# A change to a kernel

A Trainium2 kernel in raw Bass. Each change is traced through the code before it is run; then its result is given, and at the end why.

## The inputs

From the reference program:

~~~python
D_MODEL = 1024
BATCH = 1
SEQ = 512
DEPTH = 2
MEM_LEN = 256
DA_HEADS = 8
DA_HEAD_DIM = 64
DA_V_DIM = 2 * DA_HEAD_DIM
DA_WIDTH = DA_HEADS * DA_V_DIM
QK_WIDTH = DA_HEADS * 2 * DA_HEAD_DIM
LAMBDA_INIT_SCALE = 0.1
CONV_WIDTH = 512
CONV_K = 3
MEM_HEADS = 4
MEM_HEAD_DIM = 128
MEM_WIDTH = MEM_HEADS * MEM_HEAD_DIM
N_BRANCH = 3
ROPE_THETA = 10000.0
Q_BLOCK = 128
N_EXPERTS = 16
N_GROUPS = 4
EXPERTS_PER_GROUP = N_EXPERTS // N_GROUPS
TOP_K = 2
D_FF_EXPERT = 512
EXPERT_BLOCK = 128
LN_EPS = 1e-5
RMS_EPS = 1e-5
DEEPNORM_ALPHA = (2 * DEPTH) ** 0.25
DEEPNORM_BETA = (8 * DEPTH) ** -0.25
IN_SIZES = (QK_WIDTH, QK_WIDTH, DA_WIDTH, CONV_WIDTH, CONV_WIDTH, CONV_WIDTH, MEM_WIDTH, N_BRANCH * D_MODEL)
IN_COLS = sum(IN_SIZES)
IN_SPLITS = tuple(sum(IN_SIZES[:i + 1]) for i in range(len(IN_SIZES) - 1))
DEPTH_2 = 1
RWKV_WIDTH = D_MODEL // 2
RWKV_HEAD = 64
RWKV_HEADS = RWKV_WIDTH // RWKV_HEAD
DECAY_RANK = 64
AAA_RANK = 64
GATE_RANK = 128
LNX_EPS = 64e-5
def setup_inputs(seed=0):
    out = dict(first_inputs(seed))
    for name, value in second_inputs(seed + 1).items():
        if name != "x":
            out[name + "_2"] = value
    return out
def setup_inputs(seed=0):
    import zlib
    import numpy as np
    out = dict(_drawn_inputs(seed))
    spreads = {}
    factors = {'lambda_q1': 5.809,
     'lambda_q2': 4.24,
     'lambda_k2': 4.194,
     'diff_subln_g': 8.0,
     'router_bias': 6.678,
     'b_gate_2': 8.0,
     'rwkv_w2_2': 8.0,
     'rwkv_lnx_b_2': 4.518,
     's5_a_re_2': 200.0,
     's5_b_glu_2': 8.0,
     'ffn_conv_b_2': 3.472,
     's5_a_im_2': 34.576,
     's5_b_re_2': 47.888,
     's5_b_im_2': 47.624,
     's5_c_re_2': 47.864,
     's5_c_im_2': 48.096,
     's5_log_step_2': 37.2}
    for name, (base, spread) in spreads.items():
        noise = np.random.default_rng([zlib.crc32(name.encode()), seed]).standard_normal(out[name].shape)
        drawn = base * np.exp(spread * noise) if base else spread * noise
        out[name] = __import__('jax').numpy.asarray(drawn.astype(out[name].dtype))
    for name, factor in factors.items():
        out[name] = (out[name] * factor).astype(out[name].dtype)
    return out
~~~

## The kernel

This version passes the check below. Parts that the changes do not touch are left out, as marked.

~~~python
from contextlib import ExitStack, nullcontext
import math
import numpy as np
import concourse.bass as bass
from concourse import mybir
F32 = mybir.dt.float32
I32 = mybir.dt.int32
ALU = mybir.AluOpType
ACT = mybir.ActivationFunctionType
AX = mybir.AxisListType.X
P = 128
SEQ = 512
D = 1024
KT = D // P
TT = SEQ // P
# ... lines 16 to 24 left out
N_OVER = (SEQ * 2) // P - 1
# ... lines 26 to 36 left out
def constants():
    i = np.arange(P)
    chunk = i // 32
    same = chunk[:, None] == chunk[None, :]
    tables = {
        "ident": np.eye(P),
        "ones": np.ones((P, P)),
        "ones_over_d": np.full((P, P), 1.0 / D),
        "head_ones": (i[:, None] // 64 == i[None, :] // 64),
        "causal": np.where(i[None, :] <= i[:, None], 0.0, -1e30),
# ... lines 47 to 51 left out
    c = np.stack([tables[n] for n in CONST_NAMES], 1).astype(np.float32)
    t = np.arange(SEQ)
    rows = np.stack([np.broadcast_to(t % 32 != 0, (P, SEQ)), np.broadcast_to(t, (P, SEQ))], 1)
    inv_freq = (10000.0 ** (-np.arange(0, 64, 2) / 64)).astype(np.float32)
    small = np.zeros((P, 64), np.float32)
    small[:, 0] = inv_freq[i % 32]
    small[:, 1:17] = 16 - np.arange(16)
    small[:, 17:21] = 4 - np.arange(4)
    small[:, 24:24 + N_OVER] = np.arange(N_OVER) * P
    small[:, 48:64] = np.arange(E_N) * P
    small[:, 21] = np.where(i % 64 < 32, -1.0, 1.0)
    small[:, 22], small[:, 23] = LN_EPS, 1e-6
    return c, rows.astype(np.float32), small
INV_FREQ, EXPERT_KEY, GROUP_KEY, HALF_SIGN = slice(0, 1), slice(1, 17), slice(17, 21), slice(21, 22)
LAYER_EPS, CHANNEL_EPS = slice(22, 23), slice(23, 24)
OVER_START, HOME_SLOT = slice(24, 24 + N_OVER), slice(48, 64)
# ... lines 68 to 132 left out
S5_STREAM = [("s5_work", 0, 0), ("s5_mats", 0, 0)] + [("s5_tables", 0, _c) for _c in range(4)]
# ... lines 134 to 152 left out
def place_stream(names):
    slot, earlier, filled, kept = [], [], [], {}
    last, total, turn = [None] * (RING + 3), [0] * (RING + 3), 0
    for i, n in enumerate(names):
# ... lines 157 to 169 left out
        total[turn] += 0 if unfilled(n) else 32 if n[0] == "s5_mats" else 16
# ... lines 171 to 180 left out
    def plan(self, key, bank=None):
# ... lines 182 to 190 left out
    def full_sem(self, key):
        return self.full[self.of[key][0]]
    def made(self, key):
        b, n = self.of[key]
        return self.full[b], n + 1
    def free_sem(self, key):
        return self.free[self.of[key][0]]
    def read_done(self, key):
        b, n = self.of[key]
        return self.free[b], n + 1
class Tally:
    def __init__(self, sem):
        self.sem, self.base, self.made = sem, 0, 0
    def up(self):
        self.made += 1
        return self.sem
    def at(self, n):
        return self.sem, self.base + n
    def last(self):
        return self.sem, self.made
class Machine:
    def __init__(self, nc, ctx, dram):
        self.nc, self.ctx, self.dram = nc, ctx, dram
        sb, sem = self.sb, self.sem
        self.const = sb("const", [P, len(CONST_NAMES), P])
        self.small = sb("small", [P, 64])
        self.par = sb("par", [P, PARAMS.total])
        self.wr = sb("wr", [P, KT, E_N])
        self.XT = sb("XT", [P, KT, SEQ])
        self.memT = sb("memT", [P, KT, MEM])
        self.rotary = sb("rotary", [P, 2, SEQ])
        self.cos, self.sin = self.rotary[:, 0, :], self.rotary[:, 1, :]
        self.B = [sb(f"B{i}", [P, KT, SEQ]) for i in range(6)]
        self.tmp = sb("tmp", [P, 4, SEQ])
        self.T = [self.tmp[:, i, :] for i in range(4)]
        self.v = sb("vecs", [P, 64])
        self.v2 = sb("chunk_ends", [P, 64])
        self.rt = sb("rt", [P, SEQ])
        self.s5 = sb("s5_columns", [P, 3, 16])
        self.ring = [sb(f"ring{i}", [P, 4096]) for i in range(RING)]
        self.ring += [self.B[i][:, :, :].rearrange("p a b -> p (a b)") for i in (0, 4, 5)]
        ps = [ctx.enter_context(nc.psum_tensor(f"bank{i}", [P, 512], F32)) for i in range(8)]
        self.banks = Banks(ps, [sem(f"bank_full{i}") for i in range(8)], [sem(f"bank_free{i}") for i in range(8)])
        self.ring_full = [sem(f"ring_full{i}") for i in range(RING + 3)]
        self.tallies = {}
        self.table_inputs, self.loaded, self.stored = sem("table_inputs"), sem("loaded"), sem("stored")
        self.x_loaded, self.lambdas_loaded, self.memory_loaded = sem("x_loaded"), sem("lambdas_loaded"), sem("memory_loaded")
# ... lines 238 to 243 stand in the diff
        self.index = {n: i for i, n in enumerate(self.stream)}
        self.slot_at, self.earlier, self.filled = place_stream(self.stream)
        self.issued = 0
        self.last_uses = {}
        self.routed = set()
    def sb(self, name, shape, dt=F32):
        return self.ctx.enter_context(self.nc.sbuf_tensor(name, shape, dt))
    def sem(self, name):
        return self.ctx.enter_context(self.nc.semaphore(name))
    def c(self, name):
        return self.const[:, CONST_NAMES.index(name), :]
    def p(self, name, i=None):
        a, b = PARAMS.at[name]
        return self.par[:, a:b] if i is None else self.par[:, a + i:a + i + 1]
    def tally(self, name):
        if name not in self.tallies:
            self.tallies[name] = Tally(self.sem(name))
        return self.tallies[name]
    def landed(self, name):
        i = self.index[name]
        return self.ring_full[self.slot_at[i]], self.filled[i]
    def slot_of(self, name):
        return self.ring[self.slot_at[self.index[name]]]
    def slot_vacant(self, name):
        return self.last_uses[self.earlier[self.index[name]]]
    def last_use(self, name, key):
        b, use = self.banks.of[key]
        self.last_uses[self.index[name]] = (self.banks.full[b], use + 1)
    def issue_weights(self, block):
        @block.sync
        def _(sp):
            static = {n: i for i, n in enumerate(static_names())}
            while self.issued < len(self.stream):
                i = self.issued
                name = self.stream[i]
                kind, l, n = name
                if i == 1:
                    sp.wait_ge(self.ring_full[0], 16)
                    sp.wait_ge(self.x_loaded, 16)
                    for dst, src in ((self.const[:, :, :], self.dram["consts"]), (self.par[:, :], self.dram["params"]),
                                     (self.rt[:, 3 * P:4 * P], self.dram["consts"][:, CONST_NAMES.index("causal"), :])):
                        sp.dma_start(dst, src).then_inc(self.loaded, 16)
                        self.load_n += 16
                if kind in EXPERT_PART and n >= E_N and l not in self.routed:
                    break
                if self.earlier[i] is not None:
                    if self.earlier[i] not in self.last_uses:
# ... lines 291 to 303 left out
                elif kind == "s5_mats":
# ... lines 305 to 359 left out
def reduce_angle(m, dve, ang, k):
# ... lines 361 to 364 left out
    for part in (TWO_PI_1, TWO_PI_2, TWO_PI_3):
        dve.scalar_tensor_tensor(ang[:, :], k[:, :], -part, ang[:, :], ALU.mult, ALU.add).then_inc(m.tally("dve_step").up(), 1)
# ... lines 367 to 372 left out
    bank = m.banks.bank(key)
# ... lines 374 to 382 left out
HALF = SEQ // 2
LO, HI = slice(0, HALF), slice(HALF, SEQ)
# ... lines 385 to 392 left out
class SevenProducts:
    def __init__(self, m, x, token_sums):
        self.m, self.bk, self.x, self.T = m, m.banks, x, token_sums
# ... lines 396 to 407 left out
    def w(self, n, p, k):
        return quarter(self.m.slot_of(self.names[n])[:, :].rearrange("p (k c) -> p k c", c=SEQ), k, p)
# ... lines 410 to 419 left out
    def sum_weights(self, pool, n):
        m, made, w, s = self.m, self.m.tally("weight_sums"), lambda p, k: self.w(n, p, k), lambda q: self.s(n, q)
        pool.wait_ge(*m.landed(self.names[n]))
# ... lines 423 to 430 left out
    def multiply(self, pe, n, tokens_left=False, pause=None):
        m, bk, T, x = self.m, self.bk, self.T, lambda k, h: quarter(self.x, k, h)
        name = self.names[n]
        weights, tokens = m.tally("weight_sums"), m.tally("token_sums")
        def product(kind, w, t, i, start):
            out, part = self.out(kind, n, i), slice(i * P, (i + 1) * P)
            for k in range(4):
                left, right = (t[:, k, part], w[:, k, :]) if tokens_left else (w[:, k, part], t[:, k, :])
# ... lines 439 to 476 left out
        pe.wait_ge(*m.landed(name))
# ... lines 478 to 512 left out
        m, bk = self.m, self.bk
# ... lines 514 to 536 left out
    def finished(self, eng, n, p, i):
        if p == 0:
            eng.wait_ge(*self.bk.read_done(self.key("z", n, i)))
            eng.wait_ge(*self.bk.read_done(self.key("w", n, i)))
        else:
            eng.wait_ge(*self.m.tally("corner").at(2 * n + i + 1))
            eng.wait_ge(*self.bk.read_done(self.key("x", n, i)))
# ... lines 544 to 547 left out
def qkv(m, l):
    bk = m.banks
    raw = [m.B[3], m.B[4]]
    out = [m.B[0], m.B[1]]
    seven = SevenProducts(m, m.XT, blocks(m.B[5][:, 0:4, :], m.B[5][:, 4:8, :]))
# ... lines 553 to 556 left out
    with m.stage() as block:
# ... lines 558 to 567 left out
        def _(act):
            def exchange(n, c):
                seven.finished(act, n, c // 2, c % 2)
                src, dst = raw[n // 2][:, 4 * (n % 2) + c, :], out[n // 2][:, 4 * (n % 2) + c, :]
                for to, fro in ((0, 32), (32, 0), (64, 96), (96, 64)):
                    ins = act.activation(dst[to:to + 32, :], src[fro:fro + 32, :], ACT.Copy)
                ins.then_inc(m.tally("exchanged").up(), 1)
            for n in range(6):
                for c, part in enumerate((seven.keep_first, seven.keep_fifth, seven.keep_sixth, seven.last_quarter)):
                    if 0 < n < 5 and c == 3:
                        exchange(n - 1, 3)
                    part(act, n, copy_to(dest(n)))
# ... lines 580 to 633 left out
    bk = m.banks
# ... lines 635 to 781 left out
def attention(m, l):
# ... lines 783 to 786 left out
    def score(h, qb, c):
        rows = slice(64 * c, 64 * c + 64)
# ... lines 789 to 793 left out
def conv_and_memory_inputs(m, l):
    bk = m.banks
# ... lines 796 to 800 left out
    seven = SevenProducts(m, m.XT, blocks(m.B[2][:, 4:8, :], m.tmp[:, :, :]))
    place = lambda n: within(lambda c: dest[4 * n + c])
    with m.stage() as block:
# ... lines 804 to 810 left out
        def _(pe):
# ... lines 812 to 820 left out
            pe.wait_ge(*m.landed(("mem_kv", l, 0)))
# ... lines 822 to 829 left out
            pe.wait_ge(*m.landed(("mem_kv", l, 1)))
# ... lines 831 to 861 left out
        def _(dve):
# ... lines 863 to 885 left out
            for n in (1, 2):
                for i in range(2):
                    seven.finished(dve, n, 0, i)
                    seven.finished(dve, n, 1, i)
            seven.finished(dve, 0, 1, 1)
            for j in range(CT):
# ... lines 892 to 897 left out
                dve.scalar_tensor_tensor(y[:, 1:SEQ], zt[:, 0:SEQ - 1], w(1), y[:, 1:SEQ], ALU.mult, ALU.add).then_inc(m.tally("dve_step").up(), 1)
                dve.wait_ge(*m.tally("dve_step").last())
                dve.scalar_tensor_tensor(y[:, 2:SEQ], zt[:, 0:SEQ - 2], w(0), y[:, 2:SEQ], ALU.mult, ALU.add).then_inc(m.tally("dve_step").up(), 1)
# ... lines 901 to 918 left out
class S5Tables:
# ... lines 920 to 932 left out
    def angles(self, dve):
# ... lines 934 to 948 left out
        for part in (TWO_PI_1, TWO_PI_2, TWO_PI_3):
            dve.scalar_tensor_tensor(t2, k, -part, t2, ALU.mult, ALU.add).then_inc(step.up(), 1)
# ... lines 951 to 959 left out
    def constants(self, dve):
# ... lines 961 to 997 left out
        part = [self.cnew[:, 512 * i:512 * i + 512].rearrange("p (s c) -> p s c", c=32) for i in range(3)]
        dve.tensor_tensor(part[0], self.cfull[:, 0], wide(cfr), ALU.mult)
        dve.tensor_tensor(self.scratch, self.cfull[:, 1], wide(cfi), ALU.mult).then_inc(step.up(), 1)
        dve.wait_ge(*step.last())
        dve.tensor_tensor(part[0], part[0], self.scratch, ALU.subtract).then_inc(step.up(), 1)
        dve.wait_ge(*step.last())
        dve.tensor_scalar(part[1], part[0], -1.0, None, ALU.mult)
        dve.tensor_tensor(part[2], self.cfull[:, 0], wide(cfi), ALU.mult)
        dve.tensor_tensor(self.scratch, self.cfull[:, 1], wide(cfr), ALU.mult).then_inc(step.up(), 1)
        dve.wait_ge(*step.last())
        dve.scalar_tensor_tensor(part[2], part[2], -1.0, self.scratch, ALU.mult, ALU.subtract).then_inc(m.tally("s5_matrix").up(), 1)
# ... lines 1009 to 1052 left out
def merge(m, l):
    bk = m.banks
# ... lines 1055 to 1059 left out
    seven = SevenProducts(m, m.XT, blocks(m.B[5][:, 0:4, :], m.B[5][:, 4:8, :]))
    place = within(lambda c: sig[:, c, :])
    with m.stage() as block:
# ... lines 1063 to 1067 left out
        def _(pe):
            for n in range(6):
                seven.multiply(pe, n)
                for b, j in jobs[4 * n:4 * n + 4]:
                    if b == 0:
                        w = ("br_attn", l, j // 4)
                        pe.wait_ge(*m.landed(w))
# ... lines 1075 to 1077 left out
                    else:
                        w = (("br_conv", "br_mem")[b - 1], l, 0)
                        pe.wait_ge(*m.landed(w))
# ... lines 1081 to 1084 left out
        def _(act):
            for n in range(6):
                if n:
                    act.wait_ge(*bk.read_done(("branch", l, *jobs[4 * n - 1])))
                for part in (seven.keep_first, seven.keep_fifth, seven.keep_sixth):
                    part(act, n, copy_to(place))
# ... lines 1091 to 1094 left out
                for c in (2, 3, 0, 1):
                    seven.finished(act, n, c // 2, c % 2)
# ... lines 1097 to 1135 left out
        def _(pool):
# ... lines 1137 to 1149 left out
            for sem in m.tables_stored:
                pool.wait_ge(sem, 8 * 16)
        m.issue_weights(block)
def out_projection(m, l):
    seven = SevenProducts(m, m.B[0], blocks(m.B[2][:, 0:4, :], m.B[2][:, 4:8, :]))
# ... lines 1155 to 1158 left out
    with m.stage() as block:
# ... lines 1160 to 1170 left out
        def _(dve):
            seven.sum_tokens(dve)
            for n in range(2):
                for part in (seven.keep_first, seven.keep_fifth, seven.keep_sixth):
                    part(dve, n, with_input(n))
# ... lines 1176 to 1178 left out
def norm_and_route(m, l):
    bk = m.banks
    R = m.B[5]
    at = [0]
    def area(*shape):
        n = int(np.prod(shape))
# ... lines 1185 to 1200 left out
    router_gain, router_shift, logitT = area(KT, E_N), area(E_N), area(SEQ)
# ... lines 1202 to 1214 left out
    with m.stage() as block:
# ... lines 1216 to 1284 left out
        def _(pool):
# ... lines 1286 to 1291 left out
            for i in range(2):
                for q in range(TT):
# ... lines 1294 to 1296 left out
                    pool.indirect_dma_start(m.dram["slots_x"], bass.IndirectOffsetOnAxis(ap=m.slot[:, i, q:q + 1], axis=0),
# ... lines 1298 to 1430 left out
def experts(m, l):
    bk = m.banks
# ... lines 1433 to 1444 left out
    with m.stage() as block:
# ... lines 1446 to 1456 left out
        def _(pe):
# ... lines 1458 to 1488 left out
            def gate_and_up(q):
# ... lines 1490 to 1492 left out
                for what, kind in (("g", "gate"), ("u", "up")):
                    pe.wait_ge(*m.landed((kind, l, n)))
# ... lines 1495 to 1505 left out
            def down(q):
                n = order[q]
                pe.wait_ge(*m.landed(("down", l, n)))
# ... lines 1509 to 1512 left out
                with if_used(pe, n, used.get(n)):
                    for i in range(2):
                        bank = bk.bank(("y", l, q, i))
                        cols = slice(i * 512, (i + 1) * 512)
# ... lines 1517 to 1623 left out
def combine_and_norm(m, l):
    bk = m.banks
# ... lines 1626 to 1629 left out
    with m.stage() as block:
# ... lines 1631 to 1635 left out
        def _(pool):
            for q in range(TT):
                for i in range(2):
                    pool.indirect_dma_start(g[i][:, q, :], None, m.dram["slots_y"],
                                            bass.IndirectOffsetOnAxis(ap=m.slot[:, i, q:q + 1], axis=0)).then_inc(m.gathered[q], 16)
# ... lines 1641 to 1708 left out
    bk = m.banks
# ... lines 1710 to 1758 left out
                act.dma_start(dst, src).then_inc(m.loaded, 16)
                m.load_n += 16
            act.dma_start(m.dram["x_kept"], m.XT[:, :, :]).then_inc(m.stored, 16)
            m.store_n += 16
        @block.vector
        def _(dve):
            dve.tensor_tensor(m.eye, m.c("ident")[:, 0:64], m.c("ident")[:, 64:P], ALU.add)
        m.issue_weights(block)
PROJECTED = [12, 13, 14, 15, 16, 17, 4, 5, 6, 7, 0, 1, 2, 3, 8, 9, 10, 11]
SHIFTED = [j for j in PROJECTED if j < 14]
RW_BANKS, BU_BANKS, SY_BANK = (0, 1, 2, 3, 7), (4, 5), 6
DECAY = math.exp(-0.5)
def mixer(m):
    bk = m.banks
    h = lambda k: m.B[0][:, k, :]
    dest = [m.B[1][:, j, :] for j in range(8)] + [m.B[2][:, j, :] for j in range(6)]
    r, k, v = m.B[1][:, 0:4, :], m.B[1][:, 4:8, :], m.B[2][:, 0:4, :]
    low, gd = m.B[2][:, 4, :], m.B[2][:, 5, :]
    u, decay = m.B[3][:, 0:4, :], m.B[3][:, 4:8, :]
    a, g = m.B[4][:, 0:4, :], m.B[4][:, 4:8, :]
    kk, bonus = m.B[5][:, 0:4, :], m.B[5][:, 4:8, :]
    square, pinv = m.XT[:, 0:4, :], m.XT[:, 4:8, :]
    raw, diff = [m.tmp[:, i, :] for i in range(4)] + [m.XT[:, 4 + i, :] for i in range(4)], [m.rotary[:, i, :] for i in range(2)]
    seven = SevenProducts(m, m.B[0], blocks(m.B[5][:, 0:4, :], m.B[5][:, 4:8, :]))
    parts = [("in2", 0, q) for q in (3, 1, 0, 2)]
    raw_of = lambda n, c: raw[4 * (n % 2) + c]
    place = lambda n: within(lambda c: u[:, c - 2, :] if n == 0 and c >= 2 else raw_of(n, c))
    keep, norm, rstd = m.v[:, 8:12], m.v[:, 16:48], m.v[:, 48:56]
    head_cols = m.c("head_ones")[:, 0:P:64]
    tok = lambda t: slice(t * P, (t + 1) * P)
    rows = lambda par: slice(64 * par, 64 * par + 64)
    hcol = lambda par, ct: slice(ct * P + 64 * par, ct * P + 64 * par + 64)
    heads = [(par, ct) for ct in range(4) for par in range(2)]
    fold = lambda t: t.rearrange("p (c t) -> p c t", t=P)
    A, Bh, Kh, Rh = kk, a, k, r
    pair = lambda b, i: b[:, i:i + 2, :].rearrange("p a (c t) -> p a c t", t=P)
    tokB, tokK, tokV = [m.B[0][:, 0, :], m.tmp[:, 3, :]], [m.B[0][:, 1, :], m.rt[:, :]], [m.B[0][:, 2, :], m.B[0][:, 3, :]]
    M, MT, TTr = pair(m.B[0], 4), pair(m.B[0], 6), pair(m.XT, 0)
    MkT, W1, U = pair(m.XT, 2), pair(m.XT, 4), pair(m.XT, 6)
    NbT, NkT = [pair(m.B[2], 4), pair(m.B[2], 6)], [pair(m.B[3], 4), pair(m.B[3], 6)]
    gt = m.tmp[:, 0:2, :].rearrange("p a (c k) -> p (a c) k", k=64).rearrange("p (s c) k -> p s c k", c=4)
    Rt = fold(m.tmp[:, 2, :])
    yt, ysq = m.rotary[:, 0, :], m.rotary[:, 1, :]
    state = lambda n: m.state[:, (n + 7) % 8]
    grams = {"L": (A, Bh), "LT": (Bh, A), "MkT": (Kh, A), "NbT": (Bh, Rh), "NkT": (Kh, Rh)}
    work = m.slot_of(("s5_work", 0, 0))
    mats = m.slot_of(("s5_mats", 0, 0))
    work_tiles = [work[:, i * SEQ:(i + 1) * SEQ] for i in range(8)] + [mats[:, 2560 + i * SEQ:2560 + (i + 1) * SEQ] for i in range(2)]
# ... lines 1807 to 1812 stand in the diff
    glu = m.B[4][:, 0:4, :]
    n_s = 16
    with m.stage() as block:
        for n in range(4):
            seven.chunk(parts[n])
            if n == 0:
                for j in (16, 17):
                    bk.plan(("p2", j), 6 + j % 2)
        for j in range(CT):
            for i, w in enumerate("wag"):
                bk.plan(("rate", w, j), (6, 7, 0, 1, 2, 3, 4, 5)[(3 * j + i) % 8])
        turn = [0]
        def plan(*key):
            bk.plan(key, RW_BANKS[turn[0] % len(RW_BANKS)])
            turn[0] += 1
        plan("kn")
        for j in range(CT):
            plan("bo", j)
        for j in range(CT):
            plan("kb", j)
        for tg in range(TT + 1):
            if tg < TT:
                for name in "ABKV":
                    plan("tok", tg, name)
                for name in ("LT", "L"):
                    for par in range(2):
                        plan(name, tg, par)
            for rnd in range(5):
                if tg < TT:
                    for par in range(2):
                        if rnd < 4:
                            plan("sq", tg, rnd, par)
                        if rnd < 3:
                            plan("sqT", tg, rnd, par)
                        if rnd > 0:
                            plan("tt", tg, rnd, par)
                if tg > 0 and rnd < 4:
                    plan("s", tg - 1, rnd)
                if tg < TT and rnd < 3:
                    for par in range(2):
                        plan(("MkT", "NbT", "NkT")[rnd], tg, par)
                if tg < TT and rnd == 3:
                    plan("mv", tg)
            if tg > 0:
                plan("y", tg - 1)
            if tg < TT:
                for par in range(2):
                    plan("u", tg, par)
                plan("rt", tg)
                for i in range(2):
                    plan("G", tg, i)
                for i in range(2):
                    plan("H", tg, i)
            if tg > 0:
                plan("gm", tg - 1)
                plan("gv", tg - 1)
                plan("gb", tg - 1)
        for s in range(n_s):
            for p in range(2):
                bk.plan(("bu", s, p), BU_BANKS[p])
        for c in range(4):
            bk.plan(("sy", c), SY_BANK)
        for j in range(CT):
            bk.plan(("glu", j), (4, 5)[j % 2])
        @block.tensor
        def _(pe):
# ... lines 1879 to 1885 stand in the diff
                                seven.finished(pe, 0, 1, i)
                            for j in (16, 17):
                                pe.wait_ge(*bk.read_done(("p2", j)))
# ... lines 1889 to 1895 stand in the diff
                        if s % 4 == 3:
                            pe.wait_ge(*bk.vacant(("sy", (s - 2) // 4)))
                        for i in range(2):
                            for o in (s - 3, s - 2):
                                part = slice(32 * (o % 4), 32 * (o % 4) + 32)
                                vr, vi, p1, p2 = s5_buffers(o)
                                ins = pe.matmul(bk.bank(("sy", o // 4))[part, :], cmat[:, 2 * i, o, :], vr if i else p1, start=i == 0, stop=i == 1)
                        ins.then_inc(bk.full_sem(("sy", o // 4)) if o % 4 == 3 else m.tally("s5_outputs").up(), 1)
                    yield
            track = s5()
            def feed():
                next(track, None)
            for n in range(4):
                seven.multiply(pe, n)
                if n == 0:
                    name = ("in2", 0, 4)
                    pe.wait_ge(*m.landed(name))
                    for j in (16, 17):
                        project(m, pe, ("p2", j), by512(m.slot_of(name)), j % 4, KT, h)
                    m.last_use(name, ("p2", 17))
            pe.wait_ge(m.loaded, m.load_n)
            pe.wait_ge(*m.tally("rank_values").at(2))
            for j in range(CT):
                cols = slice(j * P, (j + 1) * P)
                for w, wt, x in (("w", m.lora[0:64, 0, cols], low[0:64, :]), ("a", m.lora[64:128, 0, cols], low[64:128, :]),
                                 ("g", m.lora[:, 1, cols], gd)):
                    pe.wait_ge(*bk.vacant(("rate", w, j)))
                    bank = bk.bank(("rate", w, j))
                    pe.matmul(bank[:, :], wt, x, start=True, stop=True).then_inc(bk.full_sem(("rate", w, j)), 1)
            feed()
            pe.wait_ge(*m.tally("key_squares").at(4))
            pe.wait_ge(*bk.vacant(("kn",)))
            bank = bk.bank(("kn",))
            for t in range(TT):
                for j in range(CT):
                    at = 8 * t + 2 * j
                    ins = pe.matmul(bank[:, at:at + 2], square[:, j, tok(t)], head_cols, start=True, stop=True)
            ins.then_inc(bk.full_sem(("kn",)), 1)
            for j in range(CT):
                pe.wait_ge(*m.tally("bonus_products").at(j + 1))
                pe.wait_ge(*bk.vacant(("bo", j)))
                bank = bk.bank(("bo", j))
                pe.matmul(bank[:, :], m.c("head_ones"), bonus[:, j, :], start=True, stop=True).then_inc(bk.full_sem(("bo", j)), 1)
            feed()
            pe.wait_ge(*m.tally("inverse_norms").at(1))
            for j in range(CT):
                pe.wait_ge(*bk.vacant(("kb", j)))
# ... lines 1943 to 2036 left out
            for tg in range(TT + 1):
# ... lines 2038 to 2070 left out
                if tg < TT:
# ... lines 2072 to 2097 left out
                    for odd in range(2):
                        for par, ct in heads:
                            for i in range(2):
                                c = 2 * i + odd
                                t = slice(32 * c, 32 * c + 32)
# ... lines 2103 to 2107 left out
                        for ct in range(4):
                            for left, right in ((tokB, lambda t, par: U[t, par, ct, 0:64]), (tokK, lambda t, par: tokV[tg % 2][t, hcol(par, ct)])):
                                for par in range(2):
                                    for i in range(2):
                                        c = 2 * i + odd
                                        t = slice(32 * c, 32 * c + 32)
# ... lines 2114 to 2125 left out
            pe.wait_ge(*m.landed(("glu", 0, 0)))
# ... lines 2127 to 2131 left out
            m.last_use(("s5_mats", 0, 0), ("sy", 3))
# ... lines 2133 to 2138 left out
        def _(act):
            act.dma_start(m.dram["h_kept"], m.B[0][:, :, :]).then_inc(m.stored, 16)
            m.store_n += 16
            for n in range(4):
# ... lines 2143 to 2146 left out
                for part in (seven.keep_first, seven.keep_fifth, seven.keep_sixth, seven.last_quarter):
                    part(act, n, copy_to(place(n)))
                if n == 0:
                    for j in (16, 17):
                        act.wait_ge(*bk.made(("p2", j)))
                        act.activation(u[:, j - 14, :], bk.bank(("p2", j))[:, :], ACT.Copy).then_inc(bk.free_sem(("p2", j)), 1)
# ... lines 2153 to 2170 left out
            for j in range(CT):
                act.wait_ge(*m.tally("log_decays").at(j + 1))
                act.activation(pinv[:, j, :], decay[:, j, :], ACT.Exp, scale=DECAY).then_inc(m.tally("inverse_decays").up(), 1)
                act.wait_ge(*m.tally("inverse_decays").at(j + 1))
                act.activation(decay[:, j, :], decay[:, j, :], ACT.Exp, scale=-DECAY).then_inc(m.tally("decays").up(), 1)
            def evict(key, out, view=lambda b: b):
                act.wait_ge(*bk.made(key))
                act.activation(out, view(bk.bank(key)), ACT.Copy).then_inc(bk.free_sem(key), 1)
            for tg in range(TT + 1):
                if tg < TT:
                    if tg:
                        act.wait_ge(*bk.made(("u", tg - 1, 1)))
                    evict(("tok", tg, "A"), W1[:, :, :, 64:128], lambda b: b[:, :].rearrange("p (c a v) -> p a c v", a=2, v=64))
                    if tg >= 2:
                        act.wait_ge(*bk.made(("y", tg - 2)))
                    evict(("tok", tg, "B"), tokB[tg % 2], lambda b: b[:, :])
                    evict(("tok", tg, "K"), tokK[tg % 2], lambda b: b[:, :])
                    evict(("tok", tg, "V"), tokV[tg % 2], lambda b: b[:, :])
                    for rnd in range(4):
                        for par in range(2):
                            last = ("tt" if rnd else "sqT", tg, rnd, par)
                            act.wait_ge(*bk.made(last))
                            evict(("sq", tg, rnd, par), M[:, par], lambda b: fold(b[:, :]))
                            if rnd == 0:
                                act.wait_ge(*m.tally("first_inverse").at(2 * tg + par + 1))
                            if rnd < 3:
                                evict(("sqT", tg, rnd, par), MT[:, par], lambda b: fold(b[:, :]))
                    evict(("mv", tg), W1[:, :, :, 0:64], lambda b: b[:, :].rearrange("p (a c v) -> p a c v", a=2, v=64))
                    if tg:
                        act.wait_ge(*bk.made(("y", tg - 1)))
                    for par in range(2):
                        evict(("u", tg, par), U[:, par], lambda b: fold(b[:, :]))
                    for i in range(2):
                        first = (4 * tg + 2 * i) % 8
                        evict(("H", tg, i), m.state[:, first:first + 2], lambda b: b[:, :].rearrange("p (s c v) -> p s c v", s=2, v=64))
                if tg > 0:
                    act.wait_ge(*m.tally("centred_rows").at(tg))
                    act.activation(ysq, yt, ACT.Square).then_inc(m.tally("row_squares").up(), 1)
                    act.wait_ge(*m.tally("row_variances").at(tg))
                    act.activation(rstd, rstd, ACT.Sqrt).then_inc(m.tally("row_roots").up(), 1)
            act.dma_start(m.B[0][:, :, :], m.dram["h_kept"]).then_inc(m.restored, 16)
            act.dma_start(m.XT[:, :, :], m.dram["x_kept"]).then_inc(m.restored, 16)
            for c in range(4):
                act.wait_ge(*bk.read_done(("sy", c)))
                act.activation(u[:, c, :], u[:, c, :], ACT.Gelu_apprx_tanh).then_inc(m.tally("s5_gelu").up(), 1)
            for j in range(CT):
                act.wait_ge(*bk.made(("glu", j)))
                act.activation(glu[:, j, :], bk.bank(("glu", j))[:, :], ACT.Sigmoid, bias=m.p("b_glu", j)).then_inc(bk.free_sem(("glu", j)), 1)
# ... lines 2219 to 2226 stand in the diff
                pool.tensor_tensor(k[:, j, :], k[:, j, :], pinv[:, j, :], ALU.mult).then_inc(m.tally("scaled_rows").up(), 1)
                pool.tensor_tensor(r[:, j, :], r[:, j, :], decay[:, j, :], ALU.mult).then_inc(m.tally("scaled_rows").up(), 1)
            products = m.tally("s5_products")
            for s in range(n_s):
# ... lines 2231 to 2236 stand in the diff
                pool.tensor_tensor(vi, vi, cs, ALU.mult).then_inc(products.up(), 1)
                pool.wait_ge(*products.at(2 * s + 1))
                pool.tensor_tensor(p1, p1, p2, ALU.subtract)
                pool.wait_ge(*products.at(2 * s + 2))
                pool.tensor_tensor(vr, vr, vi, ALU.add).then_inc(m.tally("s5_sums").up(), 1)
                if s % 4 == 3:
                    m.last_uses[m.index[("s5_tables", 0, s // 4)]] = products.at(2 * s + 2)
        @block.vector
        def _(dve):
            def s5():
                for s in range(n_s):
                    vr, vi, p1, p2 = s5_buffers(s)
                    cs, sn = table(s, 0), table(s, 1)
                    step = m.tally("s5_step")
                    dve.wait_ge(*m.landed(("s5_tables", 0, s // 4)))
                    if s >= 2:
                        dve.wait_ge(*m.tally("s5_sums").at(s - 1))
                    if s >= 3:
                        outputs_done(dve, s - 3)
                    dve.wait_ge(*bk.made(("bu", s, 0)))
                    dve.wait_ge(*bk.made(("bu", s, 1)))
                    re, im = bk.bank(("bu", s, 0))[:, :], bk.bank(("bu", s, 1))[:, :]
                    dve.tensor_tensor(vr, re, cs, ALU.mult).then_inc(step.up(), 1)
                    yield
                    dve.tensor_tensor(p1, im, sn, ALU.mult).then_inc(step.up(), 1)
                    yield
                    dve.tensor_tensor(p2, re, sn, ALU.mult).then_inc(bk.free_sem(("bu", s, 0)), 1)
                    yield
                    dve.tensor_tensor(vi, im, cs, ALU.mult).then_inc(bk.free_sem(("bu", s, 1)), 1)
                    yield
                    dve.wait_ge(*step.last())
                    dve.tensor_tensor(vr, vr, p1, ALU.add).then_inc(step.up(), 1)
                    yield
                    dve.wait_ge(*bk.read_done(("bu", s, 0)))
                    dve.wait_ge(*bk.read_done(("bu", s, 1)))
                    dve.tensor_tensor(vi, vi, p2, ALU.subtract).then_inc(step.up(), 1)
                    yield
                    dve.wait_ge(*step.last())
                    rho = m.rho[:, s:s + 1].broadcast_to([P, SEQ])
                    dve.tensor_tensor_scan(vr, rho, vr, 0.0, ALU.mult, ALU.add).then_inc(step.up(), 1)
                    yield
                    dve.tensor_tensor_scan(vi, rho, vi, 0.0, ALU.mult, ALU.add).then_inc(m.tally("s5_scans").up(), 1)
                    if s % 4 == 1 and s > 4:
                        yield
                        row(s // 4 - 1)
                    yield True
                yield True
# ... lines 2284 to 2301 left out
            def shift(n):
                for c in range(2 if n == 0 else 4):
                    seven.finished(dve, n, c // 2, c % 2)
                    j = 4 * parts[n][2] + c
                    src, d = raw_of(n, c), diff[c % 2]
                    dve.tensor_tensor(d[:, 1:SEQ], src[:, 0:SEQ - 1], src[:, 1:SEQ], ALU.subtract)
# ... lines 2308 to 2446 left out
def second_merge(m):
    bk = m.banks
# ... lines 2449 to 2452 left out
    seven = SevenProducts(m, m.B[0], blocks(m.B[3][:, 0:4, :], m.B[3][:, 4:8, :]))
    place = within(lambda c: sig[:, c, :])
    with m.stage() as block:
# ... lines 2456 to 2460 left out
        def _(pe):
            for n in range(4):
                seven.multiply(pe, n)
                for b, j in jobs[4 * n:4 * n + 4]:
                    w = (("br_rwkv", "br_s5")[b], 0, 0)
                    pe.wait_ge(*m.landed(w))
# ... lines 2467 to 2470 left out
        def _(act):
            for n in range(4):
                if n:
                    act.wait_ge(*bk.read_done(("branch2", *jobs[4 * n - 1])))
                for part in (seven.keep_first, seven.keep_fifth, seven.keep_sixth, seven.last_quarter):
                    part(act, n, copy_to(place))
                for c in (2, 3, 0, 1):
                    b, j = jobs[4 * n + c]
                    seven.finished(act, n, c // 2, c % 2)
# ... lines 2480 to 2503 left out
def second_out(m):
    seven = SevenProducts(m, m.B[2], blocks(m.B[3][:, 0:4, :], m.B[3][:, 4:8, :]))
    place = lambda n: within(lambda c: m.B[1][:, 4 * n + c, :])
    with m.stage() as block:
# ... lines 2508 to 2514 left out
        def _(act):
            for n in range(2):
                for part in (seven.keep_first, seven.keep_fifth, seven.keep_sixth, seven.last_quarter):
                    part(act, n, copy_to(place(n)))
# ... lines 2519 to 2530 left out
def ffn_up(m):
# ... lines 2532 to 2535 left out
    seven = SevenProducts(m, m.B[0], blocks(m.B[1][:, 0:4, :], m.B[1][:, 4:8, :]))
    place = lambda j: within(lambda c: z_tiles[4 * (j % 2) + c])
    with m.stage() as block:
# ... lines 2539 to 2567 left out
        def _(dve):
            def convolve(j, i, p):
# ... lines 2570 to 2572 left out
                seven.finished(dve, j, p, i)
                dve.tensor_scalar(dst, src, w(2), m.p("ffn_conv_b", col), ALU.mult, ALU.add).then_inc(m.tally("dve_step").up(), 1)
                dve.wait_ge(*m.tally("dve_step").last())
                dve.scalar_tensor_tensor(dst[:, 1:SEQ], src[:, 0:SEQ - 1], w(1), dst[:, 1:SEQ], ALU.mult, ALU.add).then_inc(m.tally("dve_step").up(), 1)
                dve.wait_ge(*m.tally("dve_step").last())
                dve.scalar_tensor_tensor(dst[:, 2:SEQ], src[:, 0:SEQ - 2], w(0), dst[:, 2:SEQ], ALU.mult, ALU.add).then_inc(m.tally("convolved").up(), 1)
# ... lines 2579 to 2597 left out
def ffn_down(m):
    bk = m.banks
    with m.stage() as block:
# ... lines 2601 to 2603 left out
        def _(pe):
            for k in range(FF_T):
                name = ("ffn_down", 0, k // 4)
                pe.wait_ge(*m.landed(name))
# ... lines 2608 to 2615 left out
                if k % 4 == 3:
                    used = m.tally("chunk_used")
                    ins.then_inc(used.up(), 1)
                    m.last_uses[m.index[name]] = (used.sem, used.made)
# ... lines 2620 to 2659 left out
def program(nc, dram, stop=None):
    with ExitStack() as ctx:
        m = Machine(nc, ctx, dram)
        m.block_expert = m.sb("block_expert", [P, N_OVER], I32)
        m.block_used = m.sb("block_used", [P, N_OVER], I32)
        m.slot = m.sb("slot", [P, 2, TT], I32)
        m.weight = m.sb("weight", [P, 2, TT])
        m.x_in = Alternating([m.sem("x_in0"), m.sem("x_in1")])
        m.y_out = Alternating([m.sem("y_out0"), m.sem("y_out1")])
# ... lines 2669 to 2687 left out
def _columns(a):
    return np.asarray(a, np.float32).reshape(-1, P).T
# ... lines 2690 to 2693 left out
def _params(i):
    par = np.zeros((P, PARAMS.total), np.float32)
# ... lines 2696 to 2706 left out
    for n, s in (("shift_mu", "rwkv_shift_mu_2"), ("w0", "rwkv_w0_2"), ("a0", "rwkv_a0_2"), ("k_k", "rwkv_k_k_2"),
                 ("k_a", "rwkv_k_a_2"), ("r_k", "rwkv_r_k_2"), ("lnx_w", "rwkv_lnx_w_2"), ("lnx_b", "rwkv_lnx_b_2"),
                 ("s5_re", "s5_a_re_2"), ("s5_im", "s5_a_im_2"), ("s5_d", "s5_d_2"), ("b_glu", "s5_b_glu_2"),
                 ("ffn_conv_w", "ffn_conv_w_2"), ("ffn_conv_b", "ffn_conv_b_2")):
        put(n, _columns(i[s][0]))
    put("s5_step", _columns(np.repeat(i["s5_log_step_2"][0], 64)))
    return par
def _static_chunks(i):
    out = []
    for kind, l, j in static_names():
        if kind == "in":
            out.append(_wide(i["w_in"][l][:, 512 * j:512 * j + 512]))
        elif kind == "mem_kv":
            out.append(_wide(i["w_mem_kv"][l][:, 512 * j:512 * j + 512]))
        elif kind == "br_attn":
            out.append(_wide(i["w_br_attn"][l][:, 512 * j:512 * j + 512]))
        elif kind in ("br_conv", "br_mem"):
            out.append(_tall(i["w_" + kind][l]))
        elif kind == "out":
            out.append(_wide(i["w_out"][l][:, 512 * j:512 * j + 512]))
        elif kind == "in2":
            w = i["w_in_2"][0]
            w = np.concatenate([w[:, :18 * P], np.zeros((D, 2 * P), np.float32), w[:, 18 * P:]], 1)
            out.append(_wide(w[:, 512 * j:512 * j + 512]))
        elif kind == "glu":
            w = i["s5_w_glu_2"][0].reshape(4, P, 512).transpose(1, 0, 2).reshape(P, 2048)
            out.append(np.concatenate([w, np.zeros_like(w)], 1))
        elif kind == "br_rwkv":
            out.append(_tall(i["w_branch_rwkv_2"][0]))
        elif kind == "br_s5":
            out.append(_tall(i["w_branch_s5_2"][0]))
        elif kind == "out2":
            out.append(_wide(i["w_out_2"][0][:, 512 * j:512 * j + 512]))
        elif kind == "ffn_up":
            w = i["ffn_w_up_2"][0]
            out.append(_wide(np.concatenate([w[:, 256 * j:256 * j + 256], w[:, D_FF + 256 * j:D_FF + 256 * j + 256]], 1)))
        elif kind == "ffn_down":
            w = i["ffn_w_down_2"][0][512 * j:512 * j + 512]
            out.append(_tall(np.concatenate([w, np.zeros((512 - w.shape[0], D), np.float32)], 0)))
    return np.stack(out)
def _s5_matrices(i):
    b = np.zeros((2, P, 4, P), np.float32)
    c = np.zeros((2, P, 16, 32), np.float32)
    for part, (bn, cn) in enumerate((("s5_b_re_2", "s5_c_re_2"), ("s5_b_im_2", "s5_c_im_2"))):
        bb, cc = np.asarray(i[bn][0]), np.asarray(i[cn][0])
        for g in range(32):
            st, o = g // 2, g % 2
# ... lines 2754 to 2759 stand in the diff
    const, rows, small = constants()
    tiles = lambda a: np.ascontiguousarray(a.T.reshape(KT, P, -1).transpose(1, 0, 2))
    s5_b, s5_c = _s5_matrices(i)
    wd = i["w_exp_down"].reshape(DEPTH, E_N, 4, P, D).transpose(0, 1, 3, 2, 4).reshape(DEPTH, E_N, P, 4096)
    up = lambda w: w.reshape(DEPTH, E_N, 8, P, FF_E).transpose(0, 1, 3, 2, 4).reshape(DEPTH, E_N, P, 4096)
    lora = np.zeros((P, 2, 512), np.float32)
    lora[0:64, 0], lora[64:128, 0], lora[:, 1] = i["rwkv_w2_2"][0], i["rwkv_a2_2"][0], i["rwkv_g2_2"][0]
    return {
        "xT": tiles(i["x"][0]), "memT": tiles(i["mem"][0]),
        "positions": np.ascontiguousarray(np.broadcast_to(i["positions"], (P, SEQ)).astype(np.int32)),
        "lambdas": np.ascontiguousarray(np.broadcast_to(
            np.stack([i[f"lambda_{n}"] for n in ("q1", "k1", "q2", "k2")], 1).reshape(-1), (P, DEPTH * 4 * 64))),
        "consts": const, "rows": rows, "small": small, "params": _params(i),
        "w_router": np.ascontiguousarray(i["w_router"].reshape(KT, P, E_N).transpose(1, 0, 2)),
        "w_static": _static_chunks(i),
        "w_expert": np.stack([up(i["w_exp_gate"]), up(i["w_exp_up"]), wd], 2).reshape(-1, P, 4096),
        "s5_b": s5_b, "s5_c": s5_c, "lora": lora,
    }
def kernel(**inputs):
    import concourse.bacc as _bacc
    from concourse.bass_utils import run_bass_kernel_spmd as _run
    nc = _bacc.Bacc("TRN2", target_bir_lowering=False, num_devices=1)
    arrays = {f"in_{k}": v for k, v in host_arrays(inputs).items()}
    dram = {k[3:]: nc.dram_tensor(k, v.shape, mybir.dt.from_np(v.dtype), kind="ExternalInput").ap()
            for k, v in arrays.items()}
    dram["slots_x"] = nc.dram_tensor("slots_x", (N_BLOCKS * P, D), F32, kind="Internal").ap()
    dram["slots_y"] = nc.dram_tensor("slots_y", (N_BLOCKS * P, D), F32, kind="Internal").ap()
    dram["h_kept"] = nc.dram_tensor("h_kept", (P, KT, SEQ), F32, kind="Internal").ap()
    dram["s5_tables"] = nc.dram_tensor("s5_tables", (4, P, 4096), F32, kind="Internal").ap()
    dram["s5_scaled_c"] = nc.dram_tensor("s5_scaled_c", (P, 1536), F32, kind="Internal").ap()
    dram["x_kept"] = nc.dram_tensor("x_kept", (P, KT, SEQ), F32, kind="Internal").ap()
    dram["out"] = nc.dram_tensor("out_xT", (P, KT, SEQ), F32, kind="ExternalOutput").ap()
    program(nc, dram)
    r = _run(nc, [arrays], core_ids=[0])
    got = np.asarray(r.results[0]["out_xT"])
    return np.ascontiguousarray(got.transpose(2, 1, 0).reshape(1, SEQ, D))
~~~

## The check

Each version is built for the chip and then run in the instruction-level simulator with its race detector on. The run must end, and the outputs must be finite and agree with the reference within bounds. A version can fail by a data race, a semaphore race, a deadlock, NaN or inf, wrong values, a read of memory that it has not written, or a refusal by the build. The simulator fills memory that was never written with NaN and refuses most reads of bytes that still belong to an earlier tile.

## Change 1, to the kernel above

~~~diff
--- before.py
+++ after.py
@@ -238,6 +238,8 @@
         self.load_n = self.store_n = 0
         self.pool_dma, self.pool_n = sem("pool_dma"), 0
         self.matrix_stored = sem("matrix_stored")
+        self.moved = [sem("moved0"), sem("moved1")]
+        self.moved_tile = sb("moved_tile", [P, SEQ])
         self.gathered = [sem(f"gathered{q}") for q in range(TT)]
         self.tables_stored, self.table_rows, self.restored = [sem("tables_stored0"), sem("tables_stored1")], sem("table_rows"), sem("restored")
         self.stream = stream_names()
@@ -1807,6 +1809,7 @@
     def s5_buffers(s):
         return work_tiles[2 * (s % 3)], work_tiles[6 + s % 2], work_tiles[2 * (s % 3) + 1], work_tiles[8 + s % 2]
     bmat = mats[:, 0:1024].rearrange("p (a b c) -> p a b c", a=2, c=P)
+    moved = [mats[:, 3584:4096], m.moved_tile[:, :]]
     cmat = mats[:, 1024:2560].rearrange("p (a s c) -> p a s c", a=3, c=32)
     table = lambda s, i: m.slot_of(("s5_tables", 0, s // 4))[:, (s % 4) * 1024 + i * 512:(s % 4) * 1024 + i * 512 + 512]
     glu_w = m.slot_of(("glu", 0, 0))[:, 0:2048].rearrange("p (k n) -> p k n", k=4)
@@ -1879,7 +1882,9 @@
             def s5():
                 for s in range(n_s + 2):
                     if s < n_s:
-                        part = slice(32 * (s % 4), 32 * (s % 4) + 32)
+                        parts_of = [slice(32 * g, 32 * g + 32) for g in (s % 4, (s + 1) % 4)]
+                        if s % 4 == 0:
+                            pe.wait_ge(m.moved[s // 4 % 2], 32 * (s // 8 + 1))
                         if s == 0:
                             pe.wait_ge(*m.landed(("s5_mats", 0, 0)))
                             for i in range(2):
@@ -1889,7 +1894,7 @@
                         for p in range(2):
                             pe.wait_ge(*bk.vacant(("bu", s, p)))
                             bank = bk.bank(("bu", s, p))
-                            pe.matmul(bank[:, :], bmat[part, p, s // 4, :], u[part, s // 4, :],
+                            pe.matmul(bank[:, :], bmat[parts_of[p], p, s // 4, :], (moved[s // 4 % 2] if p else u[:, s // 4, :])[parts_of[p], :],
                                       start=True, stop=True).then_inc(bk.full_sem(("bu", s, p)), 1)
                     if s >= 3 and s % 2 == 1:
                         pe.wait_ge(*m.tally("s5_sums").at(s - 1))
@@ -2219,8 +2224,18 @@
             act.wait_ge(m.restored, 2 * 16)
         @block.gpsimd
         def _(pool):
+            def move(c):
+                for to, fro in ((slice(32, P), slice(0, P - 32)), (slice(0, 32), slice(P - 32, P))):
+                    pool.dma_start(moved[c % 2][to, :], u[fro, c, :]).then_inc(m.moved[c % 2], 16)
             for n in range(4):
                 seven.sum_weights(pool, n)
+            pool.wait_ge(*m.landed(("s5_mats", 0, 0)))
+            for i in range(2):
+                seven.finished(pool, 0, 1, i)
+            for c in range(2):
+                move(c)
+            for j in (16, 17):
+                pool.wait_ge(*bk.read_done(("p2", j)))
             for j in range(CT):
                 pool.wait_ge(*m.tally("bonus_products").at(j + 1))
                 pool.wait_ge(*m.tally("decays").at(j + 1))
@@ -2231,6 +2246,8 @@
                 vr, vi, p1, p2 = s5_buffers(s)
                 cs, sn = table(s, 0), table(s, 1)
                 pool.wait_ge(*m.tally("s5_scans").at(s + 1))
+                if s in (4, 8):
+                    move(s // 4 + 1)
                 pool.tensor_tensor(p1, vr, cs, ALU.mult)
                 pool.tensor_tensor(p2, vi, sn, ALU.mult).then_inc(products.up(), 1)
                 pool.tensor_tensor(vr, vr, sn, ALU.mult)
@@ -2754,6 +2771,7 @@
             row = 32 * (st % 4) + 16 * o
             b[part, row:row + 16, st // 4, 64 * o:64 * o + 64] = bb[g].T
             c[part, 64 * o:64 * o + 64, st, 16 * o:16 * o + 16] = cc[g].T
+    b[1] = np.roll(b[1], 32, axis=0)
     return np.ascontiguousarray(b.transpose(1, 0, 2, 3)), np.ascontiguousarray(c.transpose(1, 0, 2, 3))
 def host_arrays(i):
     i = {k: np.asarray(v) for k, v in i.items()}
~~~

### Trace

1. Diff, in order.
- `Machine.__init__` adds semaphores `moved0` and `moved1`, and SBUF tile `moved_tile` [P, 512] F32, 2 KiB per partition.
- `mixer` adds `moved = [mats[:, 3584:4096], m.moved_tile[:, :]]`.
- PE `s5()`: `part` becomes `parts_of`, with row groups s%4 and (s+1)%4; a wait on `m.moved` is added when s%4 == 0.
- PE "bu" matmuls: p=1 takes its weights and moving operand from the second row group, and its moving operand from `moved`.
- Pool gets `move(c)`, waits on `s5_mats`, `finished` and "p2", and moves 0 and 1.
- The Pool loop issues moves 2 and 3 at s=4 and s=8.
- The host rolls `b[1]` by 32 along axis 0.

2. Values. `b` is (2, P, 4, P), so `b[1]` has partitions on axis 0. After the roll, row r holds old row r-32. `move` writes moved[32:128] = u[0:96] and moved[0:32] = u[96:128], which is the same rotation.
- s=0, p=1: rows 32:64 of both operands hold old rows 0:32.
- s=6, p=1: group 3, rows 96:128 hold old 64:96.
- s=15, p=1: (16)%4 = 0, rows 0:32 hold old 96:128, plane 15//4 = 3, buffer moved[1].

Products are unchanged. The roll comes after the loop that fills b; c is not rolled. `S5Tables.constants` scales `cfull` only, so no printed line consumes the old layout of b.

3. Is each matmul operand legal? Weights and moving data start on the same partition (0, 32, 64 or 96), K=32, N=512 fp32, one bank. The change puts p=0 and p=1 on different row tiles. The Trainium skill's PSUM page says different row tiles must not write one bank at the same time. Here `BU_BANKS = (4, 5)` gives p=0 bank 4 and p=1 bank 5. For s+1, `pe.wait_ge(*bk.vacant(("bu", s, p)))` demands that DVE has drained the earlier output. SY uses bank 6 and the recurrence uses 0, 1, 2, 3, 7. No shared bank arises.

4. Is the old name `part` still read? The s==0 block shows only waits. The "sy" block assigns its own `part = slice(32 * (o % 4), ...)` before use. No stale name.

5. Does moved[0] overlap anything in the slot? bmat is 0:1024, cmat is 1024:2560, and work tiles 8 and 9 are 2560:3072 and 3072:3584. The new view is 3584:4096, ending at the slot's width of 4096. The `s5_mats` fill counts 32, two DMAs; their lines are left out, but the two sources hold 1024 and 1536 columns (`s5_scaled_c` is (P, 1536)). The earlier holder of the slot is gone once `pool.wait_ge(*m.landed(("s5_mats", 0, 0)))` passes. The next holder is gated by `m.last_use(("s5_mats", 0, 0), ("sy", 3))`, after all reads of moved[0].

6. Who writes u before moves 0 and 1 read it? `place(0)` sends c=2 and c=3 to u[:, 0] and u[:, 1]. Pool waits `seven.finished(pool, 0, 1, i)` for i=0,1: corner at 1 and 2, and read_done of x. PE used exactly those values for the same tiles, and c=2,3 map to p=1,i=0,1. Both planes are covered. Planes 2 and 3 come from ACT: j=16 gives u[:, 2], j=17 gives u[:, 3]; each increments `bk.free_sem(("p2", j))`. Pool waits for both before entering its s loop, hence before moves 2 and 3.

7. Semaphore counts. Each move posts 2*16 = 32.
- s=0: moved0 >= 32*(0+1) = 32, from move 0.
- s=4: moved1 >= 32, from move 1.
- s=8: moved0 >= 32*2 = 64, from moves 0 and 2.
- s=12: moved1 >= 32*2 = 64, from moves 1 and 3.

Could move 2's increments satisfy the wait for 32 while move 0 is still partial? Move 2 is issued after `pool.wait_ge(*m.tally("s5_scans").at(s + 1))` with s=4, value 5. Scan 4 needs bu 0 through bu 4, and bu 0 needs moved0 at 32. So PE has passed that wait and move 0 has landed. For move 3, scans at 9 imply that PE passed the s=4 wait on moved1. Both DMAs of a move may interleave, but only their full sum is awaited.

8. Overwriting `moved`. Move 2 writes buffer 0, read by PE at s=0..3. Scans at 5 follow DVE's `bk.made(("bu", s, 1))` for s=0..4, and that increment is attached to the matmul, so its reads are done. Move 3 writes buffer 1, read at s=4..7; scans at 9 cover s=8. Closed for both buffers.

9. Does anything write u while a move reads it? DVE calls `row(s // 4 - 1)` at s=5, 9, 13; its body is left out. ACT's Gelu rewrites u after SY is read. Move 0 landed before bu 0; move 1 landed before bu 4; move 2 landed before bu 8, while row(2) comes at s=13; move 3 landed before bu 12. Every rewrite of its plane follows the landing. NkT sits in B[3] planes 4 to 7, outside u.

10. Circular waits? Pool's new waits stand after all four `sum_weights`, so PE's seven products are not held by them. PE waited for `s5_mats` at its first `feed()`, before "kn" and before any `scaled_rows` product, so that landing does not need Pool's later work. "p2" is drained by ACT during n=0. PE at s=8 needs move 2, issued after scan 4, which of the bu matmuls needs only bu 0..4. PE at s=12 needs move 3 after scan 8, which needs bu 8, already past its wait. The bu lead is bounded by two banks and does not reverse this. No cycle appears.

11. DMA legality. Both APs are SBUF, same dtype F32, with shapes [96, 512] and [32, 512] and partitions on dim 0. Issue from gpsimd is SWDGE, which the skill's DMA page lets post the full 16 for any shape. Possible starvation by a DVE two-port operation costs time only. Source and destination tensors differ, so the rotation has no overlap.

12. Never-written bytes: the two DMAs fill all 128 partitions of each buffer before the corresponding PE wait. Space grows by 2 KiB; RING and PARAMS are left out, so the total cannot be formed. Two more semaphores against the 256 on the core, of which some are reserved, cannot be summed either.

13. Weighing. No printed line leads to a fault. The riskiest access is move 2's overwrite of moved[0] while PE might still read it, closed by `pool.wait_ge(*m.tally("s5_scans").at(s + 1))` at s=4. The residual risk is SBUF space and the unseen lines. The forecast is that this version passes.

Verdict before the run: it passes the check (chance of passing: 84 in 100).

### Result

The version passed the check. It also gave the right result on a Trainium2 chip.

## Why change 1 passed

A near version deadlocked:

~~~text
DeadlockException: Deadlock detected!
simulate(): machine quiescent with 11 timeline(s) still parked — deadlock:
  Core 0: PL waits for SP, SP waits for PE, PE waits for PL.
  The program has branches, so an instruction said to be still to come may never run.
  Core 0: PL is stuck at I-20540 (EventSemaphore, just before kernel.py:2229): ring_full0 (Sem116) is 608 and must be >= 640. SP I-21634 (DMACopy, kernel.py:308) would add 16, but comes 1 instruction after I-21633, where SP is stuck; 5 more instructions would add to it.
[cut]
~~~

From that version to this one:

~~~diff
--- before.py
+++ after.py
@@ -2230,10 +2230,9 @@
             for n in range(4):
                 seven.sum_weights(pool, n)
-                if n == 1:
-                    pool.wait_ge(*m.landed(("s5_mats", 0, 0)))
-                    for i in range(2):
-                        seven.finished(pool, 0, 1, i)
-                    for c in range(2):
-                        move(c)
+            pool.wait_ge(*m.landed(("s5_mats", 0, 0)))
+            for i in range(2):
+                seven.finished(pool, 0, 1, i)
+            for c in range(2):
+                move(c)
             for j in (16, 17):
                 pool.wait_ge(*bk.read_done(("p2", j)))
~~~

The weakest place is where Pool's new waits stand. In this version `pool.wait_ge(*m.landed(("s5_mats", 0, 0)))` and both `finished` waits come after the whole loop of `seven.sum_weights(pool, n)`, so Pool has made every weight sum that PE's four `multiply` calls consume before it can be held for `s5_mats`.

The near version put the same waits under `if n == 1:`, ahead of the sums for n=2 and n=3. Its message names the ring: PL waits for SP, SP for PE, PE for PL. PL stands just before `move`'s first `dma_start`, at `ring_full0` 608 with 640 wanted. The missing 32 matches `32 if n[0] == "s5_mats"`. SP's next fill, I-21634, lies behind I-21633, where SP is stuck. PE is likely waiting for the `weight_sums` of n=2, and the slot that SP wants is likely freed only by a later PE use; the message names neither, and the SP lines are left out.

The rule comes from code and message: an in-order engine must not wait for a refill before it makes what the refill's chain needs. Later overwrites of `moved` are held by `s5_scans` at 5 and 9, and the `moved` counts of 32 and 64 fit two DMAs per move.

The trace in hindsight. The forecast was right. Step 10 decided it: "Pool's new waits stand after all four `sum_weights`" is the placement that separates this version from the deadlocked one. Step 10 did not establish "before any `scaled_rows` product" or that the landing needs none of Pool's later work: the printed code shows only PE's order, and the SP lines are left out. Step 5's claim about the earlier slot holder and step 9 on `row` also rest on left-out lines. Step 13 ranked move 2's overwrite as riskiest, while the near run failed at the wait's position. The pass settles the space and semaphore totals left open in step 12, and the doubts of steps 5, 9 and 10 for the simulated run.

To carry over. When an added copy makes an in-order engine wait for a ring fill, follow that fill back through the loader and the slot's last user, and check that the waiting engine has already issued everything that user needs. Check the wait's place relative to each producing call, here each `sum_weights`.
